# Modulated transformer block: two feed-forwards around paged two-branch attention, prompt and samples

A Trainium2 kernel in raw Bass, and a series of changes to it. Each change is traced through the code, then its result is given.

The kernel streams weight blocks through four `raw` slots, splits all but those of `w_ada` into `whi` and `wlo` parts, and multiplies on the PE, with ACT and DVE draining PSUM. For the eight sample tokens, cached key pages arrive in `kv` slots; `chunk_turn` transposes a chunk into a PSUM bank, `turned_chunk` copies it into a `kTs` buffer, and `chunk_scores` multiplies it by the padded queries into banks 6 and 7. There are 64 chunks per side, numbered by `NPG * s + g`, and the turns run two chunks ahead of the scores. SBUF is placed by hand: many tensors share bytes behind `region` and `area` because their lives do not meet. Counting semaphores such as `s_kTp`, `s_kTs`, `s_kS`, `s_cur` and `s_ncur` order the engines.

## The inputs

The reference program's inputs, by name, type and shape:

~~~text
x_prompt: float32 [1, 256, 1024]
x_sample: float32 [8, 1, 1024]
cache_k_moba: float32 [1, 80, 128, 8, 64]
cache_v_moba: float32 [1, 80, 128, 8, 64]
cache_k_diff: float32 [1, 80, 128, 4, 128]
cache_v_diff: float32 [1, 80, 128, 4, 128]
page_table: int32 [8, 8]
c_prompt: float32 [1, 1024]
c_sample: float32 [8, 1024]
w_ada: float32 [1, 1024, 9216]
b_ada: float32 [1, 9216]
norm_ffn1: float32 [1, 1024]
ffn1_w_gate: float32 [1, 1024, 2816]
ffn1_w_up: float32 [1, 1024, 2816]
ffn1_w_down: float32 [1, 2816, 1024]
norm_mix: float32 [1, 1024]
w_in: float32 [1, 1024, 5120]
qn_moba: float32 [1, 64]
kn_moba: float32 [1, 64]
qn_diff: float32 [1, 64]
kn_diff: float32 [1, 64]
lambda_q1: float32 [1, 64]
lambda_k1: float32 [1, 64]
lambda_q2: float32 [1, 64]
lambda_k2: float32 [1, 64]
subln_diff: float32 [1, 128]
w_branch_moba: float32 [1, 512, 1024]
w_branch_diff: float32 [1, 512, 1024]
w_out: float32 [1, 1024, 1024]
norm_ffn2: float32 [1, 1024]
ffn2_w_gate: float32 [1, 1024, 2816]
ffn2_w_up: float32 [1, 1024, 2816]
ffn2_w_down: float32 [1, 2816, 1024]
~~~

## The kernel

This version passes the check below. Parts that the changes do not touch are left out, as marked.

~~~python
from contextlib import ExitStack
import numpy as np
import concourse.bass as bass
from concourse import mybir
F32 = mybir.dt.float32
F32R = mybir.dt.float32r
I32 = mybir.dt.int32
ALU = mybir.AluOpType
ACT = mybir.ActivationFunctionType
AX = mybir.AxisListType
P = 128
D = 1024
KC = D // P
TP = 256
TS = 8
T = TP + TS
FF = 2816
FC = FF // P
NPAIR = FC // 2
NMOD = 9
PAST = 1024
PAGE = 128
NPG = PAST // PAGE
NPHYS = 80
EPS = 1e-6
LAM_INIT = 0.2
UNIT = 2048
SLOTS = 4
ADAC = NMOD * D // 512
KVS = 3
BIG = 1e30
W_FF1, W_DN1 = 0, 22
W_QKV, W_GATE, W_BR, W_OUT = 34, 46, 54, 58
W_FF2, W_DN2 = 62, 84
ADA_PRO = 4
def stream_plan():
    plan = []
    ada = lambda c: [("ada", c, 0), ("ada", c, 1)]
    for c in range(ADA_PRO):
        plan += ada(c)
    for i in range(NPAIR):
        plan += [("w", W_FF1 + 2 * i)] + ada(ADA_PRO + i) + [("w", W_FF1 + 2 * i + 1)]
    for i in range(3):
        plan += [("w", W_DN1 + 4 * i + u) for u in range(4)] + ada(ADA_PRO + NPAIR + i)
    plan += [("w", n) for n in range(W_QKV, W_DN2 + 12)]
    return plan
PLAN = stream_plan()
def slots():
    where, fills, before = {}, {}, {}
    last = [None] * SLOTS
    age, count = list(range(-SLOTS, 0)), [0] * SLOTS
    for i, key in enumerate(PLAN):
        lent = key[0] == "w" and W_GATE <= key[1] < W_OUT
        s = min(range(SLOTS - 1 if lent else SLOTS), key=lambda j: age[j])
        age[s] = i
        count[s] += 1
        where[key], fills[key], before[key] = s, count[s], last[s]
        last[s] = key
    return where, fills, before
WHERE, FILLS, BEFORE = slots()
LENT = SLOTS - 1
LENT_LAST = max(n for kind, n, *_ in PLAN if kind == "w" and n < W_GATE and WHERE[(kind, n)] == LENT)
def slot_of(key):
    return WHERE[key]
def landed(key):
    return 16 * FILLS[key]
CW = {}
def _columns():
    at = 0
    for name, w in (("ident", 128), ("blockdiag", 128), ("ones", 128), ("half", 2), ("sel9", 9), ("sel8", 8), ("perm", 128), ("sel4", 4),
                    ("negslope", 1), ("pageslope", 8), ("coef1", 1), ("coeflam", 1), ("rowA", 1), ("tri", 16),
                    ("dist", 384), ("distrow", 128), ("maskA", 512), ("maskB", 512)):
        CW[name] = (at, w)
        at += w
    return at
NCONST = _columns()
def slope_of_row(j):
    return 2.0 ** -(j + 1) if j < 8 else 2.0 ** (-2.0 * ((j - 8) // 2 + 1))
def constants():
    c = np.zeros((P, NCONST), np.float32)
    def put(name, a):
        c[:, CW[name][0]:CW[name][0] + CW[name][1]] = a
# ... lines 83 to 100 left out
    put("tri", np.broadcast_to((n[None, :] < n[:, None]).reshape(1, 16), (P, 16)))
    k = np.arange(256)
    d0 = np.where(k[None, :128] <= p[:, None], p[:, None] - k[None, :128], BIG)
    d1 = np.where(k[None] <= p[:, None] + 128, p[:, None] + 128 - k[None], BIG)
    put("dist", np.concatenate([d0, d1], 1))
    put("distrow", np.broadcast_to(PAST - np.arange(128)[None], (P, 128)))
    col = np.arange(512)
    put("maskA", col[None] // 64 == p[:, None] % 8)
    put("maskB", col[None] // 128 == p[:, None] % 8 // 2)
    return c
R_BADA, R_N1, R_N2, R_N3, R_QNA, R_KNA, R_QNB, R_KNB, R_SUB, R_LQ, R_LK, NROWS = 0, 72, 80, 88, 96, 97, 98, 99, 100, 101, 102, 103
class Chain:
    def __init__(self, eng, sem):
        self.eng, self.sem, self.base, self.n = eng, sem, 0, 0
    def link(self, ins):
        ins.then_inc(self.sem, 1)
        self.n += 1
        self.eng.wait_ge(self.sem, self.base + self.n)
    def enter(self, i, first, per):
        self.base, self.n, self.per = self.n + (i - first) * per, 0, per
        self.at = self.base
    def leave(self, before, count):
        assert self.n == self.per
        self.base, self.n = 0, before + count * self.per
def build(nc, A, O):
    ctx = ExitStack()
    with ctx:
        at = [((nc.sbuf_base + 31) // 32) * 32]
        end = nc.sbuf_usable_end
        def place(name, shape, dt=F32, where=None):
            size = int(np.prod(shape[1:])) * 4
            where = where if where is not None else at
            h = nc.alloc_sbuf_tensor_at(name, shape, dt, offset=where[0])
            where[0] = (where[0] + size + 31) // 32 * 32
            assert where[0] <= end, (name, where[0], end)
            return h
        def sem(name):
            return ctx.enter_context(nc.semaphore(name))
        const = place("const", [P, NCONST])
        raw_at = [at[0] + 4 * UNIT * s for s in range(SLOTS)]
        raw = [place(f"raw{s}", [P, UNIT]) for s in range(SLOTS)]
        whi = [place(f"whi{s}", [P, UNIT], F32R) for s in range(2)]
        wlo = [place(f"wlo{s}", [P, UNIT], F32R) for s in range(2)]
        x = place("x", [P, KC, T])
        hhi_at = at[0]
        hhi = place("hhi", [P, KC, T], F32R)
        hlo_at = at[0]
        hlo = place("hlo", [P, KC, T], F32R)
        mod = place("mod", [P, NMOD * KC, 9])
        par = place("par", [P, NROWS])
        adarow = place("adarow", [P, 512])
        csilu = place("csilu", [P, KC, 32])
        work_at = at[0]
        work = place("work", [P, KC, T])
        rstd = place("rstd", [P, 2, T])
        misc = place("misc", [P, 64])
        tmps = place("tmps", [P, 2, TS])
        ptab = place("ptab", [1, TS * NPG], I32)
        region = at[0]
        r = [region]
        ahi = place("ahi", [P, FC, T], F32R, r)
        alo = place("alo", [P, FC, T], F32R, r)
        sil = place("sil", [P, 2, T], where=r)
        act = place("act", [P, 2, T], where=r)
        yst = place("yst", [P, 2, D], where=r)
        ysts = place("ysts", [TS, D], where=r)
        r = [region]
        xtok = place("xtok", [P, 2, D], where=r)
        xtoks = place("xtoks", [TS, D], where=r)
        rows = place("rows", [NROWS, P], where=r)
        crow = place("crow", [72, P], where=r)
        r = [region]
        kv = [[place(f"kv{a}{s}", [P, 4, 512], where=r) for s in range(KVS - 1)] for a in "AB"]
        kv_lent = [place("kvA_lent", [P, 4, 512], where=[raw_at[LENT]]), place("kvB_lent", [P, 4, 512], where=[work_at])]
        qT = place("qT", [P, KC, T], where=r)
        kT = place("kT", [P, KC, T], where=r)
        vtok = place("vtok", [P, 2, D], where=r)
        vtoks = place("vtoks", [TS, D], where=r)
        gT = place("gT", [P, 2 * KC, T], where=r)
        stat = place("stat", [P, 64], where=r)
        sall_at = r[0]
        probT = place("probT", [P, NPG, P], where=r)
        area = r[0]
        qpad = [place(f"qpad{s}", [P, KC, 64], where=[sall_at + s * KC * 64 * 4]) for s in range(2)]
        r = [area]
        vT = [place(f"vT{p}", [P, 2, T], where=r) for p in range(2)]
        kst = place("kst", [P, 2, 256], where=r)
        ksts = place("ksts", [TS, 256], where=r)
        sqb = place("sqb", [P, 2, T], where=r)
        r = [area]
        kTs = [[place(f"kTs{a}{s}", [P, 512], where=r) for s in range(2)] for a in "AB"]
        r = [area]
        prob = place("prob", [P, PAST], where=r)
        b0 = place("b0", [P, P], where=r)
        ecur = place("ecur", [P, P], where=r)
        dcur = place("dcur", [TS, P], where=r)
        plog = [place(f"plog{h}", [P, 384], where=r) for h in range(2)]
        pts_at = r[0]
        r = [area]
        om = place("om", [P, 2, 512], where=r)
        r = [pts_at]
        pts = [place(f"pts{h}", [P, 384], where=r) for h in range(2)]
        ncur = place("ncur", [P, 1], where=r)
        ev0 = place("ev0", [P, P], where=r)
        osq = place("osq", [P, 4, T], where=[hhi_at + 4 * T * 4])
        r = [hlo_at]
        wpad = [place(f"wpad{s}", [P, NPG, 2, 56], where=r) for s in range(2)]
        bank = ctx.enter_context(nc.psum_tensor("bank", [P, 8, 512], F32))
        def C(name, lo=0, hi=None):
            a, w = CW[name]
            return const[:, a + lo:a + (w if hi is None else hi)]
        ident = C("ident")
        s_raw = [sem(f"raw_landed{s}") for s in range(SLOTS)]
        s_rows, s_crow, s_x, s_const = sem("rows_landed"), sem("crow_landed"), sem("x_landed"), sem("const_landed")
        s_const_late, s_ptab = sem("late_const_landed"), sem("page_table_landed")
        s_hi, s_lo, s_gemm = sem("hi_ready"), sem("lo_ready"), sem("gemm_done")
        s_ada, s_adarow, s_sel, s_mod = sem("ada_multiplied"), sem("adarow_ready"), sem("ada_turned"), sem("mod_ready")
        s_zero = sem("csilu_zeroed")
        s_parT, s_par, s_csilu = sem("params_turned"), sem("params_ready"), sem("csilu_ready")
        s_xT, s_xfirst = sem("x_turned"), sem("x_first")
        s_sq, s_ssum, s_var, s_rstd = sem("squares_ready"), sem("squares_summed"), sem("variance_ready"), sem("rstd_ready")
        s_ohi, s_olo, s_turned_g = sem("ohi_ready"), sem("olo_ready"), sem("gated_moba")
        s_h, s_hhi, s_hlo = sem("h_ready"), sem("hhi_ready"), sem("hlo_ready")
        s_sil, s_act, s_ahi, s_alo = sem("silu_ready"), sem("act_ready"), sem("ahi_ready"), sem("alo_ready")
        s_xup = sem("x_updated")
        s_coef = sem("coefficients_ready")
        s_lamsum, s_lamexp = sem("lambda_sums"), sem("lambda_exp")
        s_proj, s_nsum, s_nvar, s_nrstd, s_qk = sem("proj_out"), sem("head_squares_summed"), sem("head_variance"), sem("head_rstd"), sem("qk_ready")
        s_turn, s_tok, s_rowout = sem("kv_turned"), sem("kv_tokens_ready"), sem("kv_rows_stored")
        s_qpad, s_kTp = sem("q_padded"), [sem(f"k_turned{a}") for a in "AB"]
        s_kv = [[sem(f"kv_landed{a}{s}") for s in range(KVS)] for a in "AB"]
        s_kTs, s_kS = [sem(f"k_turned_ready{a}") for a in "AB"], [sem(f"k_scored{a}") for a in "AB"]
        s_ncur = sem("own_scores_ready")
        s_sig, s_sigend = sem("gate_out"), sem("last_gates_ready")
        s_ecur, s_cur = sem("current_products"), sem("current_scores")
        s_logit, s_prob, s_pscaled, s_diag = sem("logits_ready"), sem("probs_ready"), sem("probs_scaled"), sem("diag_ready")
        s_dps, s_dcur = sem("current_weights_psum"), sem("current_weights_ready")
        s_pT, s_pTs = sem("probs_turned"), sem("probs_turned_ready")
        s_pv, s_pvd, s_om, s_ext = sem("v_used"), sem("sample_out"), sem("sample_masked"), sem("sample_extracted")
        s_psc, s_plog, s_pexp, s_pscale = sem("prompt_scores"), sem("prompt_logits"), sem("prompt_exp"), sem("prompt_probs")
        s_ppT, s_pps, s_po, s_pout = sem("prompt_probs_turned"), sem("prompt_probs_ready"), sem("prompt_out"), sem("prompt_out_ready")
        s_samp, s_wzero, s_wpad = sem("sample_out_ready"), sem("weights_zeroed"), sem("weights_padded")
        s_osq, s_osum, s_ovar, s_orstd, s_o = sem("o_squares"), sem("o_summed"), sem("o_variance"), sem("o_rstd"), sem("o_ready")
        s_mix = sem("mix_ready")
        s_yT, s_ys, s_yout = sem("y_turned"), sem("y_staged"), sem("y_stored")
        s_vch, s_ach = sem("vector_steps"), sem("scalar_steps")
        block = ctx.enter_context(nc.Block())
        gate_w = (A["ffn1_w_gate"], A["ffn2_w_gate"])
        up_w = (A["ffn1_w_up"], A["ffn2_w_up"])
        down_w = (A["ffn1_w_down"], A["ffn2_w_down"])
        def km(w):
            return w[0].rearrange("(k p) n -> p k n", p=P)
        def ff_block(w, i):
            return km(w)[:, :, bass.ds(i * 256, 256)]
# ... lines 255 to 260 left out
            if W_QKV <= n < W_BR:
                c = (n - W_QKV) * 256
                return km(A["w_in"])[:, :, c:c + 256], KC, 256
            if W_BR <= n < W_OUT:
                w = A["w_branch_diff"] if n >= W_BR + 2 else A["w_branch_moba"]
                c = (n - W_BR) % 2 * 512
                return km(w)[:, :, c:c + 512], 4, 512
            c = (n - W_OUT) * 256
            return km(A["w_out"])[:, :, c:c + 256], KC, 256
        def half_view(tensor, key, t):
            n = key[1]
            nk, w = (KC, 256) if W_FF1 <= n < W_DN1 or W_FF2 <= n < W_DN2 else fixed_block(n)[1:]
            return tensor[:, 0:nk * w].rearrange("p (k n) -> p k n", k=nk)[:, :, t * w // 2:(t + 1) * w // 2]
        def half_done(n, t):
            return 2 * n + t + 1
        CACHE_K = (A["cache_k_moba"][0].rearrange("n t h d -> n t (h d)"), A["cache_k_diff"][0].rearrange("n t h d -> n t (h d)"))
        CACHE_V = (A["cache_v_moba"][0].rearrange("n t h d -> n t (h d)"), A["cache_v_diff"][0].rearrange("n t h d -> n t (h d)"))
        def kv_slot(ab, use):
            if use % KVS < KVS - 1:
                return kv[ab][use % KVS]
            return kv_lent[ab]
        def page_ids(eng, s):
            _, ids = nc.values_load_multi_w_load_instructions(ptab[0:1, NPG * s:NPG * s + NPG], engines=[eng.engine], min_val=0, max_val=NPHYS - 1)
            return ids
        def load_half(eng, ab, cache, ids, half, use):
            for q in range(4):
                page = ids[4 * half + q]
                eng.dma_start(kv_slot(ab, use)[:, q, :], cache[bass.ds(page, 1)].rearrange("a t d -> (a t) d")).then_inc(s_kv[ab][use % KVS], 16)
        def kv_landed(use):
            return 64 * (use // KVS + 1)
        held = [None, None]
        def kv_load(eng, ab, use):
            s, half = divmod(use % 16, 2)
            if half == 0:
                held[ab] = page_ids(eng, s)
            prev = use - KVS
            if use == KVS - 1:
                if ab == 0:
                    eng.wait_ge(s_lo, half_done(LENT_LAST, 1))
                else:
                    eng.wait_ge(s_ecur, 1)
            if 0 <= prev < 16:
                eng.wait_ge(s_kTs[ab], 4 * prev + 4)
            elif prev >= 16:
                eng.wait_ge(s_pv, 2 * (prev - 16) + ab + 1)
            load_half(eng, ab, (CACHE_K if use < 16 else CACHE_V)[ab], held[ab], half, use)
        def chunk_of(ab, g):
            return (g + 2 * ab) % 4
        def turned_chunk(eng, ab, s, g, copy):
            eng.wait_ge(s_kTp[ab], NPG * s + g + 1)
            if NPG * s + g >= 2:
                eng.wait_ge(s_kS[ab], NPG * s + g - 1)
            copy(kTs[ab][g % 2][:, :], bank[:, 2 + 2 * (g % 2) + ab, :]).then_inc(s_kTs[ab], 1)
        def gate(eng, s, func):
            eng.wait_ge(s_gemm, half_done(W_GATE + s, 1))
            b = 2 if s == 7 else 0
            nc.scalar.activation(gT[:, 2 * s:2 * s + 2, :], bank[:, b:b + 2, 0:T], func).then_inc(s_sig, 1)
        @block.sync
        def _(sp):
            def slot_free(key, shift=0):
                prev = BEFORE[key]
                if prev is None:
                    return
                if slot_of(key) == LENT and key[0] == "w" and prev[0] == "w" and prev[1] < W_GATE <= key[1]:
                    sp.wait_ge(s_pv, 2 * (4 * TS - 1 - (4 * TS - 1 - (KVS - 1)) % KVS - 16) + 1)
                if prev[0] == "ada":
                    sp.wait_ge(s_ada, prev[1] + 1 + shift)
                else:
                    sp.wait_ge(s_lo, half_done(prev[1], 1) + 2 * shift)
            def load_ada(c, half, key, shift=0):
                slot_free(key, shift)
                src = A["w_ada"][0].rearrange("(k p) n -> p k n", p=P)[:, 4 * half:4 * half + 4, bass.ds(c * 512, 512)]
                s = slot_of(key)
                sp.dma_start(raw[s][:, :].rearrange("p (k n) -> p k n", k=4), src).then_inc(s_raw[s], 16)
            def load_w(n):
                src, nk, w = fixed_block(n)
                slot_free(("w", n))
                s = slot_of(("w", n))
                sp.dma_start(raw[s][:, 0:nk * w].rearrange("p (k n) -> p k n", k=nk), src).then_inc(s_raw[s], 16)
            def load_ff(w, i, key, shift=0):
                slot_free(key, shift)
                s = slot_of(key)
                sp.dma_start(raw[s][:, :].rearrange("p (k n) -> p k n", k=KC), ff_block(w, i)).then_inc(s_raw[s], 16)
            for c in range(ADA_PRO):
                for half in range(2):
                    load_ada(c, half, ("ada", c, half))
            def ff1_step(i, first, rate):
                d = i - first if rate else 0
                load_ff(gate_w[0], i, ("w", W_FF1 + 2 * first), 2 * d)
                load_ada(ADA_PRO + i, 0, ("ada", ADA_PRO + first, 0), d)
                load_ada(ADA_PRO + i, 1, ("ada", ADA_PRO + first, 1), d)
                load_ff(up_w[0], i, ("w", W_FF1 + 2 * first + 1), 2 * d)
            ff1_step(0, 0, 0)
            with sp.Fori(1, NPAIR) as i:
                ff1_step(i, 1, 1)
            for i in range(3):
                for u in range(4):
                    load_w(W_DN1 + 4 * i + u)
                c = ADA_PRO + NPAIR + i
                for half in range(2):
                    load_ada(c, half, ("ada", c, half))
            for u in range(6):
                load_w(W_QKV + u)
# ... lines 364 to 382 left out
            def ff2_pair(i, key_pair, d):
                load_ff(gate_w[1], i, ("w", W_FF2 + 2 * key_pair), 2 * d)
                load_ff(up_w[1], i, ("w", W_FF2 + 2 * key_pair + 1), 2 * d)
# ... lines 386 to 429 left out
        def _(a):
# ... lines 431 to 435 left out
            def hi(n, t, key=None, d=0):
                key = key or ("w", n)
                s = slot_of(key)
                a.wait_ge(s_raw[s], landed(key) + 16 * d)
                if not (isinstance(n, int) and n < 2):
                    recut = isinstance(n, int) and n in (W_BR, W_BR + 1, W_OUT, W_OUT + 1)
                    a.wait_ge(s_gemm, half_done(n, 1 if recut else t) - 4)
                nc.scalar.activation(half_view(whi[key[1] % 2], key, t), half_view(raw[s], key, t), ACT.Copy).then_inc(s_hi, 1)
            def ada_row(c):
                a.wait_ge(s_ada, c + 1)
                if not (isinstance(c, int) and c == 0):
                    a.wait_ge(s_sel, c)
                nc.scalar.activation(adarow[:, :], bank[:, 4, :], ACT.Copy).then_inc(s_adarow, 1)
            def squares(cb, ready, count):
                a.wait_ge(ready, count)
                nc.scalar.activation(work[:, 2 * cb:2 * cb + 2, :], x[:, 2 * cb:2 * cb + 2, :], ACT.Square).then_inc(s_sq, 1)
            def root(ap, ready, count, done):
                a.wait_ge(ready, count)
                nc.scalar.activation(ap, ap, ACT.Sqrt).then_inc(done, 1)
            def norm_hi(t):
                sh = 3 * t * KC
                for c in range(KC):
                    a.wait_ge(s_h, KC * t + c + 1)
                    nc.scalar.activation(hhi[:, c, 0:TP], work[:, c, 0:TP], ACT.Identity, bias=mod[:, sh + c, 0:1]).then_inc(s_hhi, 1)
            def silu(i, base, pairs):
                a.wait_ge(s_gemm, half_done(base + 2 * i, 1))
                if not (isinstance(i, int) and i + pairs == 0):
                    a.wait_ge(s_act, pairs + i)
                nc.scalar.activation(sil[:, :, :], bank[:, 0:2, 0:T], ACT.Silu).then_inc(s_sil, 1)
            def act_hi(i, pairs):
                a.wait_ge(s_act, pairs + i + 1)
                nc.scalar.activation(ahi[:, bass.ds(2 * i, 2), :], act[:, :, :], ACT.Copy).then_inc(s_ahi, 1)
# ... lines 468 to 500 left out
            def y_out(cb):
                a.wait_ge(s_yT, cb + 1)
                nc.scalar.activation(yst[:, :, cb * 256:cb * 256 + 256], bank[:, 4, :].rearrange("p (a n) -> p a n", a=2), ACT.Copy).then_inc(s_ys, 1)
                nc.scalar.activation(ysts[:, cb * 256:cb * 256 + 256], bank[0:TS, 5, 0:256], ACT.Copy).then_inc(s_ys, 1)
            def down(first, ada):
                for m in range(3, 27 if ada else 24):
                    if ada and m in (12, 20):
                        ada_row(ADA_PRO + NPAIR + (m - 12) // 8)
                    if not ada and m in (14, 20):
                        y_out((m - 14) // 6)
                    if ada and m in (11, 17, 23):
                        squares((m - 11) // 6, s_xup, (m - 11) // 6 + 1)
                    hi(first + m // 2, m % 2)
# ... lines 514 to 555 left out
            for s in range(TS):
                if s == 0:
                    a.wait_ge(s_rowout, 16 * 16)
                    a.wait_ge(s_turn, 8)
                for g in range(NPG):
                    if g == 2 and 1 <= s <= 6:
                        gate(a, s - 1, ACT.Sigmoid)
# ... lines 563 to 568 left out
            nc.scalar.activation(prob[:, :], prob[:, :], ACT.Exp, bias=stat[:, 3:4], accum_out=stat[:, 4:5])
            nc.scalar.activation(stat[:, 5:6], ncur[:, :], ACT.Exp, bias=stat[:, 3:4]).then_inc(s_prob, 1)
            gate(a, 6, ACT.Copy)
            gate(a, 7, ACT.Copy)
            def prompt_exp(c):
                for h in range(2):
                    a.wait_ge(s_plog, 2 * c + h + 1)
                    o = 16 * h + 16
                    nc.scalar.activation(plog[h][:, 0:128], plog[h][:, 0:128], ACT.Exp, bias=stat[:, o + 3:o + 4], accum_out=stat[:, o + 5:o + 6])
                    nc.scalar.activation(plog[h][:, 128:384], plog[h][:, 128:384], ACT.Exp, bias=stat[:, o + 4:o + 5],
                                         accum_out=stat[:, o + 6:o + 7]).then_inc(s_pexp, 1)
# ... lines 580 to 583 left out
            def pad_weights(c):
                if c >= 2:
                    a.wait_ge(s_pv, 4 * (c - 1))
                nc.scalar.activation(wpad[c % 2][:, :, :, 24:32], probT[:, :, :].rearrange("p g (a r) -> p g a r", a=2)[:, :, :, 8 * c:8 * c + 8],
                                     ACT.Copy).then_inc(s_wpad, 1)
# ... lines 589 to 646 left out
        def _(v):
            ch = Chain(v, s_vch)
            dve = nc.vector
            def lo(n, t, key=None, d=0):
                key = key or ("w", n)
                s = slot_of(key)
                v.wait_ge(s_raw[s], landed(key) + 16 * d)
                v.wait_ge(s_hi, half_done(n, t))
                dve.tensor_tensor(half_view(wlo[key[1] % 2], key, t), half_view(raw[s], key, t), half_view(whi[key[1] % 2], key, t).bitcast(F32),
                                  ALU.subtract).then_inc(s_lo, 1)
            def mod_add(c):
                v.wait_ge(s_sel, c + 1)
                b = par[:, bass.ds(R_BADA + 4 * c, 4)].unsqueeze(2).broadcast_to([P, 4, 9])
                dve.tensor_tensor(mod[:, bass.ds(4 * c, 4), :], bank[:, 5, 0:36].rearrange("p (t m) -> p t m", t=4), b, ALU.add).then_inc(s_mod, 1)
            def coefficients(t, row):
                m0 = (3 * t + 1) * KC
                gain = par[:, row:row + KC].unsqueeze(2).broadcast_to([P, KC, 9])
                ch.link(dve.scalar_tensor_tensor(out=mod[:, m0:m0 + KC, :], in0=mod[:, m0:m0 + KC, :], scalar=1.0, in1=gain, op0=ALU.add, op1=ALU.mult))
            def variance(t):
                v.wait_ge(s_ssum, t + 1)
                ch.link(dve.tensor_scalar(rstd[:, 0, :], bank[:, 6, 0:T], 1.0 / D, EPS, ALU.mult, ALU.add))
                dve.reciprocal(rstd[:, 0, :], rstd[:, 0, :]).then_inc(s_var, 1)
# ... lines 669 to 677 left out
                def scaled(c):
                    dve.scalar_tensor_tensor(out=work[:, c, 0:TP], in0=x[:, c, 0:TP], scalar=mod[:, sc + c, 0:1], in1=rstd[:, 0, 0:TP],
                                             op0=ALU.mult, op1=ALU.mult).then_inc(s_h, 1)
# ... lines 681 to 688 left out
            def act_mul(i, base, pairs):
                v.wait_ge(s_sil, pairs + i + 1)
                v.wait_ge(s_gemm, half_done(base + 2 * i + 1, 1))
                dve.tensor_tensor(act[:, :, :], sil[:, :, :], bank[:, 2:4, 0:T], ALU.mult).then_inc(s_act, 1)
            def act_lo(i, ahis):
                v.wait_ge(s_ahi, ahis + i + 1)
                dve.tensor_tensor(alo[:, bass.ds(2 * i, 2), :], act[:, :, :], ahi[:, bass.ds(2 * i, 2), :].bitcast(F32), ALU.subtract).then_inc(s_alo, 1)
# ... lines 696 to 772 left out
            def head_variance(u):
                v.wait_ge(s_nsum, nk)
                if nk > 1:
                    v.wait_ge(s_qk, nk - 1)
                ch.link(dve.tensor_scalar(rstd[:, :, :], bank[:, 6:8, 0:T], 1.0 / 64, EPS, ALU.mult, ALU.add))
                dve.reciprocal(rstd[:, :, :], rstd[:, :, :]).then_inc(s_nvar, 1)
            def head_norm(u):
                ab, kind, p = u // 6, u % 6 // 2, u % 2
                v.wait_ge(s_nrstd, nk)
                dst = (qT, kT)[kind][:, 4 * ab + 2 * p:4 * ab + 2 * p + 2, :]
                g = 8 + 2 * kind + ab
                dve.scalar_tensor_tensor(out=dst, in0=dst, scalar=misc[:, g:g + 1], in1=rstd[:, :, :], op0=ALU.mult, op1=ALU.mult).then_inc(s_qk, 1)
# ... lines 785 to 796 left out
            for buf in range(2):
                ins = dve.memset(qpad[buf][:, :, :], 0.0)
            ch.link(ins)
            def pad_q(s):
                if s >= 2:
                    for ab in range(2):
                        v.wait_ge(s_kS[ab], NPG * (s - 1))
                for h in range(2):
                    ins = dve.tensor_scalar(qpad[s % 2][:, :, 30 + h], qT[:, :, TP + s], C("half", h, h + 1), None, ALU.mult)
                ins.then_inc(s_qpad, 1)
            pad_q(0)
# ... lines 808 to 819 left out
            v.wait_ge(s_cur, 1)
            dve.tensor_copy(ncur[:, :], bank[:, 7, 0:1]).then_inc(s_ncur, 1)
            v.wait_ge(s_rowout, 16 * 16)
            for s in range(TS):
                for g in range(NPG):
                    if g == 4 and s <= 6:
                        lo(W_GATE + s + 1, 1)
# ... lines 827 to 831 left out
            for ab in range(2):
                v.wait_ge(s_kS[ab], NPG * TS)
            v.wait_ge(s_const_late, 16)
            ch.link(dve.tensor_scalar(b0[:, :], C("distrow"), C("negslope"), None, ALU.mult))
# ... lines 836 to 849 left out
            ch.link(dve.tensor_tensor(stat[:, 48:56].rearrange("p (b g) -> p b g", b=4), C("pageslope").rearrange("p (b g) -> p b g", b=4), pen, ALU.add))
            for g in range(NPG):
                ins = dve.scalar_tensor_tensor(out=prob[:, 128 * g:128 * g + 128], in0=bank[:, 6 + g // 4, 128 * (g % 4):128 * (g % 4) + 128],
                                               scalar=stat[:, 48 + g:49 + g], in1=b0[:, :], op0=ALU.add, op1=ALU.add)
            ch.link(ins)
            ch.link(dve.tensor_reduce(stat[:, 2:3], prob[:, :], AX.X, ALU.max))
            ch.link(dve.tensor_tensor(stat[:, 2:3], stat[:, 2:3], ncur[:, :], ALU.max))
            dve.tensor_scalar(stat[:, 3:4], stat[:, 2:3], -1.0, None, ALU.mult).then_inc(s_logit, 1)
            v.wait_ge(s_prob, 1)
# ... lines 859 to 879 left out
            def o_variance(cols, src, count):
                v.wait_ge(s_osum, count)
                ch.link(dve.tensor_scalar(cols, src, 1.0 / P, EPS, ALU.mult, ALU.add))
                dve.reciprocal(cols, cols).then_inc(s_ovar, 1)
# ... lines 884 to 965 left out
        def _(pe):
            mm = nc.tensor.matmul
            def product(b, slot, k, w, col, xh, xl, start, stop):
                wh = whi[slot][:, k * w + col:k * w + col + P]
                wl = wlo[slot][:, k * w + col:k * w + col + P]
                out = bank[:, b, 0:T]
                mm(out, wh, xh, start=start, stop=False)
                mm(out, wh, xl, start=False, stop=False)
                return mm(out, wl, xh, start=False, stop=stop)
            def block_half(b, n, parity, half, xh, xl, nk=KC, w=256, k0=0, first=True, last=True, chunks=None):
                pe.wait_ge(s_lo, half_done(n, half))
                per = w // P // 2
                for t in range(half * per, half * per + per):
                    for k in range(nk):
                        if chunks and t == 0:
                            pe.wait_ge(chunks[0], chunks[1](k))
                        ins = product(b + t, parity, k, w, t * P, xh[:, k0 + k, :], xl[:, k0 + k, :], first and k == 0, last and k == nk - 1)
                ins.then_inc(s_gemm, 1)
            def ada(c, key_c=None, d=0):
# ... lines 985 to 987 left out
                for half in range(2):
# ... lines 989 to 991 left out
                    for j in range(4):
                        ins = mm(bank[32 * j:32 * j + 32, 4, :], csilu[:, 4 * half + j, :], raw[s][:, 512 * j:512 * j + 512], start=(half == 0), stop=(half == 1))
                ins.then_inc(s_ada, 1)
            def ada_turn(c):
                pe.wait_ge(s_adarow, c + 1)
                if not (isinstance(c, int) and c == 0):
                    pe.wait_ge(s_mod, c)
                for t in range(4):
                    ins = mm(bank[:, 5, 9 * t:9 * t + 9], adarow[:, P * t:P * t + P], C("sel9"), start=True, stop=True)
                ins.then_inc(s_sel, 1)
            def norm_sum(t, cb):
                pe.wait_ge(s_sq, 4 * t + cb + 1)
                for c in (2 * cb, 2 * cb + 1):
                    ins = mm(bank[:, 6, 0:T], C("ones"), work[:, c, :], start=(c == 0), stop=(c == KC - 1))
                if cb == 3:
                    ins.then_inc(s_ssum, 1)
# ... lines 1008 to 1025 left out
            pe.wait_ge(s_par, 2)
            mm(bank[:, 6, 0:2], C("ones"), misc[:, 2:4], start=True, stop=True).then_inc(s_lamsum, 1)
            for c in range(1, ADA_PRO):
                ada(c)
# ... lines 1030 to 1034 left out
            def ff_gate(i, n, pairs, chunks=None):
                if not (isinstance(i, int) and i + pairs == 0):
                    pe.wait_ge(s_sil, pairs + i)
                for t in range(2):
                    block_half(0, n, 0, t, hhi, hlo, chunks=chunks)
            def ff_up(i, n, pairs):
                if not (isinstance(i, int) and i + pairs == 0):
                    pe.wait_ge(s_act, pairs + i)
                for t in range(2):
                    block_half(2, n, 1, t, hhi, hlo)
# ... lines 1045 to 1101 left out
            for u in range(14):
# ... lines 1103 to 1110 left out
                kind = w % 6 // 2
                if 0 < u < 13 and kind < 2:
                    pe.wait_ge(s_proj, w + 1)
                    if nk:
                        pe.wait_ge(s_nvar, nk)
                    for t in range(2):
                        ins = mm(bank[:, 6 + t, 0:T], C("blockdiag"), sqb[:, t, :], start=True, stop=True)
                    ins.then_inc(s_nsum, 1)
                    nk += 1
                w = u - 2
                kind = w % 6 // 2
                if w >= 0 and kind > 0:
                    ab, p = w // 6, w % 2
                    if kind == 1:
                        pe.wait_ge(s_qk, 4 * ab + p + 3)
                    else:
                        pe.wait_ge(s_proj, w + 1)
                    if tk:
                        pe.wait_ge(s_tok, 2 * tk)
                    else:
                        pe.wait_ge(s_mod, ADAC)
                    for t in range(2):
                        src = kT[:, 4 * ab + 2 * p + t, :] if kind == 1 else vT[p][:, t, :]
                        for tt in range(2):
                            nc.tensor.transpose(bank[:, 4, 256 * tt + P * t:256 * tt + P * t + P], src[:, P * tt:P * tt + P], ident)
                        ins = nc.tensor.transpose(bank[0:TS, 5, P * t:P * t + P], src[:, TP:T], ident)
                    ins.then_inc(s_turn, 1)
                    tk += 1
                if u < 12:
                    block_half(2 * (u % 2), n, n % 2, 1, hhi, hlo)
            pe.wait_ge(s_ecur, 1)
            mm(bank[:, 7, 0:1], ev0[:, :], C("ones", 0, 1), start=True, stop=True).then_inc(s_cur, 1)
            def chunk_turn(s, g):
                for ab in range(2):
                    use = 2 * s + g // 4
                    m = chunk_of(ab, g)
                    if g % 4 == 0:
                        pe.wait_ge(s_kv[ab][use % KVS], kv_landed(use))
                    if NPG * s + g >= 2:
                        pe.wait_ge(s_kTs[ab], NPG * s + g - 1)
                    b = 2 + 2 * (g % 2) + ab
                    for q in range(4):
                        ins = nc.tensor.transpose(bank[:, b, P * q:P * q + P], kv_slot(ab, use)[:, q, P * m:P * m + P], ident)
                    ins.then_inc(s_kTp[ab], 1)
            def chunk_scores(s, g):
                pe.wait_ge(s_qpad, s + 1)
                for ab in range(2):
                    m = chunk_of(ab, g)
                    at_ = 30 - (4 * s + 2 * ab)
                    pe.wait_ge(s_kTs[ab], NPG * s + g + 1)
                    mm(bank[32 * m:32 * m + 32, 6 + g // 4, :], qpad[s % 2][:, 4 * ab + m, at_:at_ + 32], kTs[ab][g % 2][:, :],
                       start=(s == 0 and g % 4 < 2), stop=(s == TS - 1 and g % 4 >= 2)).then_inc(s_kS[ab], 1)
            def gate_block(s, halves=(0, 1)):
                if s == 0:
                    pe.wait_ge(s_proj, 12)
                else:
                    pe.wait_ge(s_sig, s if s < 7 else 6)
                for t in halves:
                    block_half(2 if s == 7 else 0, W_GATE + s, (W_GATE + s) % 2, t, hhi, hlo)
            pe.wait_ge(s_proj, 12)
            pe.wait_ge(s_tok, 16)
            pe.wait_ge(s_nvar, nk)
            chunk_turn(0, 0)
            chunk_turn(0, 1)
            pe.wait_ge(s_ncur, 1)
            for s in range(TS):
                for g in range(0, NPG, 2):
                    for ahead in (g + 2, g + 3):
                        if ahead < NPG:
                            chunk_turn(s, ahead)
                        elif s + 1 < TS:
                            chunk_turn(s + 1, ahead - NPG)
                    chunk_scores(s, g)
                    chunk_scores(s, g + 1)
                    if s < 6 and g % 4 == 2:
                        gate_block(s, (g // 4,))
            gate_block(6)
            gate_block(7)
            def prompt_scores(c):
                for h in range(2):
                    r0, r1 = 64 * h, 64 * h + 64
                    mm(bank[:, h, 0:128], qT[r0:r1, c, 0:128], kT[r0:r1, c, 0:128], start=True, stop=True)
                    mm(bank[:, h, 128:384], qT[r0:r1, c, 128:256], kT[r0:r1, c, 0:256], start=True, stop=True).then_inc(s_psc, 1)
            pe.wait_ge(s_sig, 7)
            prompt_scores(0)
            pe.wait_ge(s_pscaled, 1)
            for g in range(NPG):
                ins = mm(bank[:, 6 + g // 4, P * (g % 4):P * (g % 4) + P], prob[:, P * g:P * g + P], C("perm"), start=True, stop=True)
            ins.then_inc(s_pT, 1)
            pe.wait_ge(s_diag, 1)
            pe.wait_ge(s_sig, TS)
            mm(bank[0:TS, 3, 0:P], C("sel8"), ecur[:, :], start=True, stop=True).then_inc(s_dps, 1)
            def o_sum(c):
                pe.wait_ge(s_pout, c + 1)
                if c > 4:
                    pe.wait_ge(s_ovar, c - 4)
                mm(bank[:, 7, 0:TP], C("ones"), osq[:, c - 4, 0:TP], start=True, stop=True).then_inc(s_osum, 1)
            npp = 0
            pe.wait_ge(s_pTs, 1)
            pe.wait_ge(s_dcur, 1)
            for c in range(KC):
# ... lines 1212 to 1215 left out
                for half in range(2):
                    for ab in range(2):
                        use = 16 + 2 * c + half
                        pe.wait_ge(s_kv[ab][use % KVS], kv_landed(use))
                        for q in range(4):
                            ins = mm(bank[32 * q:32 * q + 32, 4 + ab, :], wpad[c % 2][:, 4 * half + q, ab, w0:w0 + 32], kv_slot(ab, use)[:, q, :],
                                     start=(half == 0 and c % 4 == 0), stop=(half == 1 and q > 0 and c % 4 == 3))
                        ins.then_inc(s_pv, 1)
                if c % 4 == 3:
                    for ab in range(2):
                        r0 = 64 * ab + 32 * (c // 4)
                        ins = mm(bank[0:32, 4 + ab, :], dcur[:, r0:r0 + 32], vtoks[:, 512 * ab:512 * ab + 512], start=False, stop=True)
                    ins.then_inc(s_pvd, 1)
                for h in range(2 if c < 4 else 1):
# ... lines 1230 to 1245 left out
                for h in range(2 if c < 4 else 1):
                    wd = 64 if c < 4 else 128
                    v0 = P * c + 64 * h
                    out = bank[64 * h:64 * h + wd, 2, :]
                    mm(out[:, 0:TP], vtok[:, 0, v0:v0 + wd], pts[h][:, 0:256], start=True, stop=False)
                    ins = mm(out[:, 128:TP], vtok[:, 1, v0:v0 + wd], pts[h][:, 256:384], start=False, stop=True)
                ins.then_inc(s_po, 1)
                if c % 4 == 3:
                    pe.wait_ge(s_om, c // 4 + 1)
                    for f in range(KC):
                        ins = mm(bank[:, 3, TS * f + c - 3:TS * f + c + 1], om[:, f // 4, P * (f % 4):P * (f % 4) + P], C("sel4"), start=True, stop=True)
                    ins.then_inc(s_ext, 1)
            o_sum(KC - 1)
            for q in range(4):
# ... lines 1260 to 1266 left out
                for t in range(2):
                    block_half(4 * half, n, n % 2, t, hhi, hlo, nk=4, w=512, k0=4 * ab)
                    if q == 0 and t == 0:
                        pe.wait_ge(s_osq, 1)
                        pe.wait_ge(s_ovar, 4)
                        mm(bank[:, 7, TP:TP + 32].rearrange("p (c s) -> p c s", s=TS), C("ones"), osq[:, :, TP:T],
                           start=True, stop=True).then_inc(s_osum, 1)
            for cb in range(4):
# ... lines 1275 to 1293 left out
OUTS = [("y_prompt", (1, TP, D)), ("y_sample", (TS, 1, D)),
# ... lines 1295 to 1298 left out
DIRECT = ["x_prompt", "x_sample", "cache_k_moba", "cache_v_moba", "cache_k_diff", "cache_v_diff", "page_table", "w_ada",
          "ffn1_w_gate", "ffn1_w_up", "ffn1_w_down", "w_in", "w_branch_moba", "w_branch_diff", "w_out",
          "ffn2_w_gate", "ffn2_w_up", "ffn2_w_down"]
def kernel(**inputs):
# ... lines 1303 to 1314 left out
    A = {k: nc.dram_tensor(f"in_{k}", a.shape, mybir.dt.from_np(a.dtype), kind="ExternalInput").ap() for k, a in arrays.items()}
    O = {k: nc.dram_tensor(f"out_{k}", s, F32, kind="ExternalOutput").ap() for k, s in OUTS}
# ... lines 1317 to 1320 left out
~~~

## The check

Each version is built for the chip and then run in the instruction-level simulator with its race detector on. The run must end, and the outputs must be finite and agree with the reference within bounds. A version can fail by a data race (a PSUM bank conflict among them), a semaphore race, a deadlock, NaN or inf, wrong values, a read of memory that it has not written, or a refusal by the build. The simulator fills memory that was never written with NaN and refuses most reads of bytes that still belong to an earlier tile.

## Change 1, to the kernel above

~~~diff
--- before.py
+++ after.py
@@ -28,6 +28,7 @@
 SLOTS = 4
 ADAC = NMOD * D // 512
 KVS = 3
+KTS = 4
 BIG = 1e30
 W_FF1, W_DN1 = 0, 22
 W_QKV, W_GATE, W_BR, W_OUT = 34, 46, 54, 58
@@ -148,10 +149,12 @@
         hlo = place("hlo", [P, KC, T], F32R)
         mod = place("mod", [P, NMOD * KC, 9])
         par = place("par", [P, NROWS])
+        adarow_at = at[0]
         adarow = place("adarow", [P, 512])
         csilu = place("csilu", [P, KC, 32])
         work_at = at[0]
         work = place("work", [P, KC, T])
+        rstd_at = at[0]
         rstd = place("rstd", [P, 2, T])
         misc = place("misc", [P, 64])
         tmps = place("tmps", [P, 2, TS])
@@ -188,7 +191,9 @@
         ksts = place("ksts", [TS, 256], where=r)
         sqb = place("sqb", [P, 2, T], where=r)
         r = [area]
-        kTs = [[place(f"kTs{a}{s}", [P, 512], where=r) for s in range(2)] for a in "AB"]
+        kTs = [[place(f"kTs{a}{s}", [P, 512], where=r) for s in range(KTS - 1)] for a in "AB"]
+        kTs[0].append(place("kTsA_last", [P, 512], where=[rstd_at]))
+        kTs[1].append(place("kTsB_last", [P, 512], where=[adarow_at]))
         r = [area]
         prob = place("prob", [P, PAST], where=r)
         b0 = place("b0", [P, P], where=r)
@@ -308,9 +313,9 @@
             return (g + 2 * ab) % 4
         def turned_chunk(eng, ab, s, g, copy):
             eng.wait_ge(s_kTp[ab], NPG * s + g + 1)
-            if NPG * s + g >= 2:
-                eng.wait_ge(s_kS[ab], NPG * s + g - 1)
-            copy(kTs[ab][g % 2][:, :], bank[:, 2 + 2 * (g % 2) + ab, :]).then_inc(s_kTs[ab], 1)
+            if NPG * s + g >= KTS:
+                eng.wait_ge(s_kS[ab], NPG * s + g - KTS + 1)
+            copy(kTs[ab][g % KTS][:, :], bank[:, 2 + 2 * (g % 2) + ab, :]).then_inc(s_kTs[ab], 1)
         def gate(eng, s, func):
             eng.wait_ge(s_gemm, half_done(W_GATE + s, 1))
             b = 2 if s == 7 else 0
@@ -1158,7 +1163,7 @@
                     m = chunk_of(ab, g)
                     at_ = 30 - (4 * s + 2 * ab)
                     pe.wait_ge(s_kTs[ab], NPG * s + g + 1)
-                    mm(bank[32 * m:32 * m + 32, 6 + g // 4, :], qpad[s % 2][:, 4 * ab + m, at_:at_ + 32], kTs[ab][g % 2][:, :],
+                    mm(bank[32 * m:32 * m + 32, 6 + g // 4, :], qpad[s % 2][:, 4 * ab + m, at_:at_ + 32], kTs[ab][g % KTS][:, :],
                        start=(s == 0 and g % 4 < 2), stop=(s == TS - 1 and g % 4 >= 2)).then_inc(s_kS[ab], 1)
             def gate_block(s, halves=(0, 1)):
                 if s == 0:
~~~

The change deepens the `kTs` ring from two to `KTS` buffers per side, the last ones placed over `rstd` and `adarow`, and loosens the `s_kS` wait accordingly. Two things are to be checked: whether the `s_kS` wait in `turned_chunk` keeps each buffer until its scores are taken, and whether `ncur` lies outside every `kTs` buffer written while its value is still needed.

Call a chunk i = `NPG * s + g`. It goes to `kTs[ab][g % KTS]`, and since 8 is a multiple of 4, that buffer last held chunk i-4. The wait `NPG * s + g - KTS + 1` asks `s_kS[ab]` for i-3, and each score adds one, so scores 0 to i-4 are finished. The ring wait holds.

Count bytes from `area`. Three 2048-byte buffers per side put `kTs[1][2]` at 10240 to 12288. `prob` through the second `plog` end at 8704, two `pts` of 1536 bytes end at 11776, and `ncur` takes 11776 to 11808, inside that buffer.

`dve.tensor_copy(ncur[:, :], bank[:, 7, 0:1])` raises `s_ncur`. PE passes `pe.wait_ge(s_ncur, 1)` and then issues `chunk_turn(0, 2)`, whose copy on side B fills `kTs[1][2]`. The `ALU.max` with `ncur[:, :]` stands behind `v.wait_ge(s_kS[ab], NPG * TS)`, after sixteen such copies. It reads turned keys where the own scores stood.

Verdict: it reads memory that it has not written, or goes out of bounds.

Result: the version read memory that it had not written, or went out of bounds.

~~~text
RuntimeError: Attempt to read data for sbuf tensor ncur_117 (id: 74) accessed memory that's potentially conflicting with
  - kTsB2_105 (line 134, 
~~~

## Change 2, to the kernel above

~~~diff
--- before.py
+++ after.py
@@ -28,6 +28,7 @@
 SLOTS = 4
 ADAC = NMOD * D // 512
 KVS = 3
+KTS = 4
 BIG = 1e30
 W_FF1, W_DN1 = 0, 22
 W_QKV, W_GATE, W_BR, W_OUT = 34, 46, 54, 58
@@ -148,12 +149,15 @@
         hlo = place("hlo", [P, KC, T], F32R)
         mod = place("mod", [P, NMOD * KC, 9])
         par = place("par", [P, NROWS])
+        adarow_at = at[0]
         adarow = place("adarow", [P, 512])
         csilu = place("csilu", [P, KC, 32])
         work_at = at[0]
         work = place("work", [P, KC, T])
+        rstd_at = at[0]
         rstd = place("rstd", [P, 2, T])
         misc = place("misc", [P, 64])
+        ncur = place("ncur", [P, 1])
         tmps = place("tmps", [P, 2, TS])
         ptab = place("ptab", [1, TS * NPG], I32)
         region = at[0]
@@ -188,7 +192,9 @@
         ksts = place("ksts", [TS, 256], where=r)
         sqb = place("sqb", [P, 2, T], where=r)
         r = [area]
-        kTs = [[place(f"kTs{a}{s}", [P, 512], where=r) for s in range(2)] for a in "AB"]
+        kTs = [[place(f"kTs{a}{s}", [P, 512], where=r) for s in range(KTS - 1)] for a in "AB"]
+        kTs[0].append(place("kTsA_last", [P, 512], where=[rstd_at]))
+        kTs[1].append(place("kTsB_last", [P, 512], where=[adarow_at]))
         r = [area]
         prob = place("prob", [P, PAST], where=r)
         b0 = place("b0", [P, P], where=r)
@@ -200,7 +206,6 @@
         om = place("om", [P, 2, 512], where=r)
         r = [pts_at]
         pts = [place(f"pts{h}", [P, 384], where=r) for h in range(2)]
-        ncur = place("ncur", [P, 1], where=r)
         ev0 = place("ev0", [P, P], where=r)
         osq = place("osq", [P, 4, T], where=[hhi_at + 4 * T * 4])
         r = [hlo_at]
@@ -308,9 +313,9 @@
             return (g + 2 * ab) % 4
         def turned_chunk(eng, ab, s, g, copy):
             eng.wait_ge(s_kTp[ab], NPG * s + g + 1)
-            if NPG * s + g >= 2:
-                eng.wait_ge(s_kS[ab], NPG * s + g - 1)
-            copy(kTs[ab][g % 2][:, :], bank[:, 2 + 2 * (g % 2) + ab, :]).then_inc(s_kTs[ab], 1)
+            if NPG * s + g >= KTS:
+                eng.wait_ge(s_kS[ab], NPG * s + g - KTS + 1)
+            copy(kTs[ab][g % KTS][:, :], bank[:, 2 + 2 * (g % 2) + ab, :]).then_inc(s_kTs[ab], 1)
         def gate(eng, s, func):
             eng.wait_ge(s_gemm, half_done(W_GATE + s, 1))
             b = 2 if s == 7 else 0
@@ -1158,7 +1163,7 @@
                     m = chunk_of(ab, g)
                     at_ = 30 - (4 * s + 2 * ab)
                     pe.wait_ge(s_kTs[ab], NPG * s + g + 1)
-                    mm(bank[32 * m:32 * m + 32, 6 + g // 4, :], qpad[s % 2][:, 4 * ab + m, at_:at_ + 32], kTs[ab][g % 2][:, :],
+                    mm(bank[32 * m:32 * m + 32, 6 + g // 4, :], qpad[s % 2][:, 4 * ab + m, at_:at_ + 32], kTs[ab][g % KTS][:, :],
                        start=(s == 0 and g % 4 < 2), stop=(s == TS - 1 and g % 4 >= 2)).then_inc(s_kS[ab], 1)
             def gate_block(s, halves=(0, 1)):
                 if s == 0:
~~~

The change deepens the `kTs` ring to `KTS` buffers per side, two of them over `rstd` and `adarow`, loosens the `s_kS` wait, and moves `ncur` beside `misc`. Two things are to be checked: whether every tensor now under a `kTs` buffer is dead before `turned_chunk` writes there, and whether the `s_kS` wait holds each buffer until `chunk_scores` has read it.

From `area`, the six ring buffers there cover bytes 0 to 12288. Beneath lie `vT`, `kst`, `ksts` and `sqb` (0 to 9408) and `ev0` (11776 to 12288). The `vT` transposes end at `s_turn` 8, the row stores at `s_rowout` 256, and the `sqb` products are over when PE passes `pe.wait_ge(s_nvar, nk)` with nk = 8. `ev0` is read by the matmul that raises `s_cur`; the `ncur` copy waits for it, and PE waits for `s_ncur` before `chunk_turn(0, 2)` feeds `kTs[1][2]`. For `rstd`, the last key turn waits for `s_qk` at 4 + 1 + 3 = 8, so all eight `head_norm` reads are over. For `adarow`, `pe.wait_ge(s_mod, ADAC)` covers all 18 turns. `ncur` has its own bytes after `misc`. The tensors from `prob` to `pts` come to life later: `prob` is written behind `v.wait_ge(s_kS[ab], NPG * TS)`, and `plog` and `pts` hold prompt scores, which PE starts after the last `chunk_scores`.

Chunk i reuses the buffer of chunk i-4 and waits for `s_kS[ab]` at i-3. The Trainium skill's page "TensorE: Matmul & The Clock Gate" states that matmuls complete in program order, so that count includes the score of i-4.

Verdict: it passes the check.

Result: the version passed the check.

## Change 3, to the kernel above

~~~diff
--- before.py
+++ after.py
@@ -28,6 +28,7 @@
 SLOTS = 4
 ADAC = NMOD * D // 512
 KVS = 3
+KTS = 4
 BIG = 1e30
 W_FF1, W_DN1 = 0, 22
 W_QKV, W_GATE, W_BR, W_OUT = 34, 46, 54, 58
@@ -148,10 +149,12 @@
         hlo = place("hlo", [P, KC, T], F32R)
         mod = place("mod", [P, NMOD * KC, 9])
         par = place("par", [P, NROWS])
+        adarow_at = at[0]
         adarow = place("adarow", [P, 512])
         csilu = place("csilu", [P, KC, 32])
         work_at = at[0]
         work = place("work", [P, KC, T])
+        rstd_at = at[0]
         rstd = place("rstd", [P, 2, T])
         misc = place("misc", [P, 64])
         tmps = place("tmps", [P, 2, TS])
@@ -188,7 +191,9 @@
         ksts = place("ksts", [TS, 256], where=r)
         sqb = place("sqb", [P, 2, T], where=r)
         r = [area]
-        kTs = [[place(f"kTs{a}{s}", [P, 512], where=r) for s in range(2)] for a in "AB"]
+        kTs = [[place(f"kTs{a}{s}", [P, 512], where=r) for s in range(KTS - 1)] for a in "AB"]
+        kTs[0].append(place("kTsA_last", [P, 512], where=[rstd_at]))
+        kTs[1].append(place("kTsB_last", [P, 512], where=[adarow_at]))
         r = [area]
         prob = place("prob", [P, PAST], where=r)
         b0 = place("b0", [P, P], where=r)
~~~

The change allocates four `kTs` buffers per side, two of them over `rstd` and `adarow`, and leaves `turned_chunk` and `chunk_scores` indexing with `g % 2`. Two things are to be checked: whether the `kTs` buffers actually written stay clear of `ncur` while it is live, and whether the two-deep `s_kS` wait still matches the buffers that `turned_chunk` and `chunk_scores` select.

`turned_chunk` and `chunk_scores` both index `kTs[ab][g % 2]`, so entries 2 and 3 of each side, among them the two over `rstd` and `adarow`, are never touched by those lines. From `area`, entries 0 and 1 are bytes 0 to 4096 for side A and 6144 to 10240 for side B. `ncur` follows two `plog` ending at 8704 and two `pts` ending at 11776, so it occupies 11776 to 11808 and is clear. Side B now lies over `kst`, `ksts` and `sqb`, which end at 9408. Both `a` and `v` wait for `s_rowout` at 256 before their first chunk, and the PE passes `pe.wait_ge(s_nvar, nk)` after the last `sqb` product, so these are dead. `pts`, also partly under side B, holds prompt probabilities, which PE starts after the last `chunk_scores`.

Chunk i = `NPG * s + g` overwrites the buffer of chunk i-2. The unchanged wait asks `s_kS[ab]` for i-1, which counts scores 0 to i-2. `chunk_scores` waits for `s_kTs[ab]` at i+1 and picks by the same `g % 2`, so depth, wait and both selections agree.

Verdict: it passes the check.

Result: the version passed the check.

## Change 4, on top of change 2

~~~diff
--- before.py
+++ after.py
@@ -1163,7 +1163,7 @@
                     m = chunk_of(ab, g)
                     at_ = 30 - (4 * s + 2 * ab)
                     pe.wait_ge(s_kTs[ab], NPG * s + g + 1)
-                    mm(bank[32 * m:32 * m + 32, 6 + g // 4, :], qpad[s % 2][:, 4 * ab + m, at_:at_ + 32], kTs[ab][g % KTS][:, :],
+                    mm(bank[32 * m:32 * m + 32, 6 + g // 4, :], qpad[s % 2][:, 4 * ab + m, at_:at_ + 32], kTs[ab][g % 2][:, :],
                        start=(s == 0 and g % 4 < 2), stop=(s == TS - 1 and g % 4 >= 2)).then_inc(s_kS[ab], 1)
             def gate_block(s, halves=(0, 1)):
                 if s == 0:
~~~

The change makes `chunk_scores` select its `kTs` buffer with `g % 2`, while `turned_chunk` goes on selecting with `g % KTS`. Two things are to be checked: whether the `s_kS` wait in `turned_chunk` covers the buffer that `chunk_scores` reads, and whether `chunk_scores` reads for each `g` the buffer that `turned_chunk` filled for that same `g`.

The PE program turns chunks 0 and 1, then 2 and 3, scores 0 and 1, turns 4 and 5, and scores 2 and 3. The copy of chunk 4 on side A writes `kTs[0][4 % KTS]`, which is `kTs[0][0]`. It waits for `s_kTp[0]` at 5, which the turn of chunk 4 gives before score 2 is issued, and for `s_kS[0]` at 4 - 4 + 1 = 1, which score 0 gives. Score 2 now reads `kTs[0][2 % 2]`, again `kTs[0][0]`, and asks `s_kTs[0]` for 3, not for 5. Nothing puts the copy of chunk 4 behind that read: `s_kS[0]` would have to be 3. Write and read of `kTs[0][0]` are unordered, a data race.

At the second place, chunk 2 was copied into `kTs[0][2]`, while its score takes `kTs[0][0]`, which was filled with chunk 0. That gives wrong scores as well, but values are compared when the outputs are complete, while the race arises at chunk 4 of the first sample.

Verdict: it fails with a data race.

Result: the version failed with a data race.

~~~text
RaceCondition: Single-core race (core 0)
WRITE(kTsA0_101) without proper synchronization with prior op READ(kTsA0_101) which is PE instruction #2537, but this WRITE is only synchronized with PE instructions through #2524.
Prior Instruction I-8482 :  PE Matmult wait:S[k_turned_readyA]>=3 out=[dt.float32@bank_set+265216:[[4096, 32], [1, 512]]] in=[dt.float32@kTsA0_101_set:[[512, 128], [1, 512]], dt.float32@qpad0_94_set+158:[[512, 128], [1, 32]]] start_tensor_calc=False stop_tensor_calc=False tile_size=(128, 32) tile_position=(0, 64)  update:S[k_scoredA]++1
Current Instruction I-4521 : ACT Activation wait:S[k_scoredA]>=1 out=[dt.float32@kTsA0_101_set:[[512, 128], [1, 512]]] in=[dt.float32@bank_set+1024:[[4096, 128], [1, 512]], 0, 1, 0] func=ActivationFunctionType.Copy  update:S[k_turned_readyA]++1
~~~

## Change 5, on top of change 3

~~~diff
--- before.py
+++ after.py
@@ -157,6 +157,7 @@
         rstd_at = at[0]
         rstd = place("rstd", [P, 2, T])
         misc = place("misc", [P, 64])
+        ncur = place("ncur", [P, 1])
         tmps = place("tmps", [P, 2, TS])
         ptab = place("ptab", [1, TS * NPG], I32)
         region = at[0]
@@ -205,7 +206,6 @@
         om = place("om", [P, 2, 512], where=r)
         r = [pts_at]
         pts = [place(f"pts{h}", [P, 384], where=r) for h in range(2)]
-        ncur = place("ncur", [P, 1], where=r)
         ev0 = place("ev0", [P, P], where=r)
         osq = place("osq", [P, 4, T], where=[hhi_at + 4 * T * 4])
         r = [hlo_at]
@@ -1163,7 +1163,7 @@
                     m = chunk_of(ab, g)
                     at_ = 30 - (4 * s + 2 * ab)
                     pe.wait_ge(s_kTs[ab], NPG * s + g + 1)
-                    mm(bank[32 * m:32 * m + 32, 6 + g // 4, :], qpad[s % 2][:, 4 * ab + m, at_:at_ + 32], kTs[ab][g % 2][:, :],
+                    mm(bank[32 * m:32 * m + 32, 6 + g // 4, :], qpad[s % 2][:, 4 * ab + m, at_:at_ + 32], kTs[ab][g % KTS][:, :],
                        start=(s == 0 and g % 4 < 2), stop=(s == TS - 1 and g % 4 >= 2)).then_inc(s_kS[ab], 1)
             def gate_block(s, halves=(0, 1)):
                 if s == 0:
~~~

The change moves `ncur` beside `misc` and makes `chunk_scores` select its `kTs` buffer with `g % KTS`, leaving `turned_chunk` at `g % 2`. Two things are to be checked: whether each `kTs` buffer that `chunk_scores` reads holds the chunk that `turned_chunk` copied for that `g`, and whether `ncur` at its new address keeps the own scores until they are read.

`turned_chunk` writes `kTs[ab][g % 2]`, so on side A its copies go to entries 0 and 1. `chunk_scores` now reads `kTs[ab][g % KTS]`. Scores 0 and 1 read entries 0 and 1, filled with chunks 0 and 1. Chunk 2 is copied into entry 0 once `s_kS[0]` is 1, which raises `s_kTs[0]` to 3. Score 2 waits for exactly that count and then reads `kTs[0][2]`, which no copy has filled.

From `area` that entry is bytes 4096 to 6144. `vT[1]` occupies 2112 to 4224 and `kst` 4224 to 6272, so the entry holds the tail of a transposed value tensor and staged rows. The read takes bytes that belong to earlier tensors, already at the third chunk of the first sample; a chip would score against that stale content.

`ncur` has its own 32-byte step between `misc` and `tmps`, outside every ring buffer, so the own scores copied behind `v.wait_ge(s_cur, 1)` stay there. That place is in order.

Verdict: it reads memory that it has not written, or goes out of bounds.

Result: the version read memory that it had not written, or went out of bounds.

~~~text
RuntimeError: Attempt to read data for sbuf tensor kTsA2_103 (id: 60) accessed memory that's potentially conflicting with
  - vT1_97 (line 134, 
~~~

## Change 6, on top of change 2

~~~diff
--- before.py
+++ after.py
@@ -157,7 +157,6 @@
         rstd_at = at[0]
         rstd = place("rstd", [P, 2, T])
         misc = place("misc", [P, 64])
-        ncur = place("ncur", [P, 1])
         tmps = place("tmps", [P, 2, TS])
         ptab = place("ptab", [1, TS * NPG], I32)
         region = at[0]
@@ -206,6 +205,7 @@
         om = place("om", [P, 2, 512], where=r)
         r = [pts_at]
         pts = [place(f"pts{h}", [P, 384], where=r) for h in range(2)]
+        ncur = place("ncur", [P, 1], where=r)
         ev0 = place("ev0", [P, P], where=r)
         osq = place("osq", [P, 4, T], where=[hhi_at + 4 * T * 4])
         r = [hlo_at]
@@ -1163,7 +1163,7 @@
                     m = chunk_of(ab, g)
                     at_ = 30 - (4 * s + 2 * ab)
                     pe.wait_ge(s_kTs[ab], NPG * s + g + 1)
-                    mm(bank[32 * m:32 * m + 32, 6 + g // 4, :], qpad[s % 2][:, 4 * ab + m, at_:at_ + 32], kTs[ab][g % KTS][:, :],
+                    mm(bank[32 * m:32 * m + 32, 6 + g // 4, :], qpad[s % 2][:, 4 * ab + m, at_:at_ + 32], kTs[ab][g % 2][:, :],
                        start=(s == 0 and g % 4 < 2), stop=(s == TS - 1 and g % 4 >= 2)).then_inc(s_kS[ab], 1)
             def gate_block(s, halves=(0, 1)):
                 if s == 0:
~~~

The change puts `ncur` back behind `pts` and makes `chunk_scores` select its `kTs` buffer with `g % 2`, while `turned_chunk` keeps `g % KTS`. Two things are to be checked: whether `ncur` shares no bytes with a `kTs` buffer written during its life, and whether `chunk_scores` reads for every `g` the buffer that `turned_chunk` filled for it.

From `area`, two `pts` end at 11776 and `ncur` takes 11776 to 11808, while `kTs[1][2]` is 10240 to 12288. `turned_chunk` writes that buffer for chunk 2, after `s_ncur`, so the own scores are lost. The read that meets this, the `ALU.max` with `ncur[:, :]`, stands behind `v.wait_ge(s_kS[ab], NPG * TS)`, after all 64 scores. The other place breaks sooner.

Chunk 2 is copied into `kTs[0][2]`, but its score reads `kTs[0][2 % 2]`, the buffer filled with chunk 0. The copy of chunk 4 writes `kTs[0][4 % KTS]`, also `kTs[0][0]`. It waits for `s_kTp[0]` at 5, and PE turns chunk 4 before it issues score 2; it also waits for `s_kS[0]` at 4 - 4 + 1 = 1, met by score 0. Score 2 itself waits for `s_kTs[0]` at 3. So the write of chunk 4 and the read by score 2 have no order between them: a data race on `kTs[0][0]` within the first sample.

Verdict: it fails with a data race.

Result: the version failed with a data race.

~~~text
RaceCondition: Single-core race (core 0)
WRITE(kTsA0_100) without proper synchronization with prior op READ(kTsA0_100) which is PE instruction #2537, but this WRITE is only synchronized with PE instructions through #2524.
Prior Instruction I-8482 :  PE Matmult wait:S[k_turned_readyA]>=3 out=[dt.float32@bank_set+265216:[[4096, 32], [1, 512]]] in=[dt.float32@kTsA0_100_set:[[512, 128], [1, 512]], dt.float32@qpad0_93_set+158:[[512, 128], [1, 32]]] start_tensor_calc=False stop_tensor_calc=False tile_size=(128, 32) tile_position=(0, 64)  update:S[k_scoredA]++1
Current Instruction I-4521 : ACT Activation wait:S[k_scoredA]>=1 out=[dt.float32@kTsA0_100_set:[[512, 128], [1, 512]]] in=[dt.float32@bank_set+1024:[[4096, 128], [1, 512]], 0, 1, 0] func=ActivationFunctionType.Copy  update:S[k_turned_readyA]++1
~~~
